# A change to a kernel

A Trainium2 kernel in Tile. Each change is traced through the code before it is run; then its result is given, and at the end why.

## The inputs

From the reference program:

~~~python
D_MODEL = 1024
BATCH = 1
SEQ = 512
DEPTH = 1
D_MIX = D_MODEL
HEAD_DIM = 64
SB_HEADS = 8
SB_WIDTH = SB_HEADS * HEAD_DIM
SG_HEADS = 8
SG_WIDTH = SG_HEADS * HEAD_DIM
D_IN = 3 * SB_WIDTH + 2 * SG_WIDTH
CHUNK = 128
Q_BLOCK = 128
N_GROUPS = 4
EXPERTS_PER_GROUP = 8
TOP_K = 2
D_EXPERT = 512
EPS = 1e-6
kernel_name = "hymba_style_stickbreak_sgmlp_hiermoe"
_drawn_inputs = setup_inputs
def setup_inputs(seed: int = 0) -> dict:
    key = jax.random.key(seed)
    ks = jax.random.split(key, 20)
    f32 = jnp.float32
    nrm = lambda k, shape, s: jax.random.normal(k, shape, f32) * s
    gain = lambda k, shape: 1.0 + 0.02 * jax.random.normal(k, shape, f32)
    L, G, E = DEPTH, N_GROUPS, EXPERTS_PER_GROUP
    return {
        "x": jax.random.normal(ks[0], (BATCH, SEQ, D_MODEL), f32),
        "attn_norm_g": gain(ks[1], (L, D_MODEL)),
        "w_in": nrm(ks[2], (L, D_MODEL, D_IN), D_MODEL ** -0.5),
        "sg_norm_g": gain(ks[3], (L, SG_WIDTH)),
        "w_spatial": nrm(ks[4], (L, SG_HEADS, CHUNK, CHUNK), CHUNK ** -0.5),
        "b_spatial": gain(ks[5], (L, SG_HEADS, CHUNK)),
        "sb_out_norm_g": gain(ks[6], (L, SB_WIDTH)),
        "sg_out_norm_g": gain(ks[7], (L, SG_WIDTH)),
        "w_out": nrm(ks[8], (L, D_MIX, D_MODEL), D_MIX ** -0.5),
        "ffn_norm_g": gain(ks[9], (L, D_MODEL)),
        "w_router_group": nrm(ks[10], (L, D_MODEL, G), D_MODEL ** -0.5),
        "b_router_group": nrm(ks[11], (L, G), 0.01),
        "w_router_expert": nrm(ks[12], (L, G, D_MODEL, E), D_MODEL ** -0.5),
        "b_router_expert": nrm(ks[13], (L, G, E), 0.01),
        "w_gate": nrm(ks[14], (L, G, E, D_MODEL, D_EXPERT), D_MODEL ** -0.5),
        "w_up": nrm(ks[15], (L, G, E, D_MODEL, D_EXPERT), D_MODEL ** -0.5),
        "w_down": nrm(ks[16], (L, G, E, D_EXPERT, D_MODEL), D_EXPERT ** -0.5),
        "final_norm_g": gain(ks[17], (D_MODEL,)),
    }
def setup_inputs(seed=0):
    import zlib
    import numpy as np
    out = dict(_drawn_inputs(seed))
    spreads = {}
    factors = {'sg_norm_g': 5.018,
     'b_spatial': 3.899,
     'sb_out_norm_g': 3.166,
     'sg_out_norm_g': 4.167,
     'ffn_norm_g': 3.012,
     'b_router_group': 4.4,
     'b_router_expert': 4.963,
     'final_norm_g': 2.876}
    for name, (base, spread) in spreads.items():
        noise = np.random.default_rng([zlib.crc32(name.encode()), seed]).standard_normal(out[name].shape)
        drawn = base * np.exp(spread * noise) if base else spread * noise
        out[name] = __import__('jax').numpy.asarray(drawn.astype(out[name].dtype))
    for name, factor in factors.items():
        out[name] = (out[name] * factor).astype(out[name].dtype)
    return out
~~~

## The kernel

This version passes the check below.

~~~python
from contextlib import ExitStack
import concourse.bass as bass
import concourse.tile as tile
from concourse import mybir
from concourse.masks import make_identity
from concourse._compat import with_exitstack
F32 = mybir.dt.float32
F32R = mybir.dt.float32r
BF = mybir.dt.bfloat16
I32 = mybir.dt.int32
AF = mybir.ActivationFunctionType
OP = mybir.AluOpType
AX = mybir.AxisListType
ET = mybir.EngineType
PS = bass.MemoryType.PSUM
DR = bass.MemoryType.DRAM
P = 128
T = 512
NCH = 4
D = 1024
KD = 8
NH = 8
E = 32
F = 512
EPS = 1e-6
BIG = 1.0e30
SLOTS = 96
SL0 = 48
SL2 = 64
SL1 = SLOTS - SL0
R0 = SLOTS - SL2
PAD = 4096.0
NRB = 2
NRC = 0
NSB = 8
NYB = 3
CB = 1
EV = (0, 1)
SPL = (0, 0, 1, 1, 2, 3, 4, 5, 5, 6, 7, 8, 9, 9, 9, 9, 9, 9)
POOLP = ((0, 2), (0, 2), (0,))
@with_exitstack
def layer_kernel(ctx, tc, xr, xT, gT, w_inT, w_inR, sgg, wsT, bsp, sbg, sog, w_out, ffp, ffg, wr, br,
                 w_gate, w_up, w_down, fing, out, dbg=None):
    nc = tc.nc
    dma = nc.sync.dma_start
    def bcast(ap2d, cols):
        return bass.AP(tensor=ap2d.tensor, offset=ap2d.offset, ap=[[0, P], [1, cols]])
    per = ctx.enter_context(tc.tile_pool(name="per", bufs=1))
    split = ctx.enter_context(tc.tile_pool(name="split", bufs=NSB))
    splits = [split] * NSB
    ringa = ctx.enter_context(tc.tile_pool(name="ringa", bufs=2))
    dram = ctx.enter_context(tc.tile_pool(name="dram", bufs=1, space=DR))
    h = per.tile([P, NCH, D], F32, name="h")
    xn_d = dram.tile([T, D], F32, name="xn_d")
    def raw_tile(name, pool=None):
        return (pool or ringa).tile([P, 4096], F32, tag="raw", name=name)
    def next_split():
        splits.append(splits.pop(0))
        return splits[-1]
    def more_splits(n, name):
        pool = ctx.enter_context(tc.tile_pool(name=name, bufs=n, side="right"))
        splits[:0] = [pool] * n
    def split_piece(src, name, pool=False):
        hi, lo = (next_split().tile(list(src.shape), F32R, tag="hi", name=f"{i}_{name}") for i in ("hi", "lo"))
        nc.scalar.copy(hi, src)
        if pool:
            nc.gpsimd.tensor_tensor(lo, src, hi.bitcast(F32), op=OP.subtract)
        else:
            nc.vector.tensor_tensor(lo, src, hi.bitcast(F32), op=OP.subtract)
        return hi, lo
    def mm3(ps, l, r, first, last):
        (lh, ll), (rh, rl) = l, r
        nc.tensor.matmul(ps, lh, rh, start=first, stop=False)
        nc.tensor.matmul(ps, lh, rl, start=False, stop=False)
        nc.tensor.matmul(ps, ll, rh, start=False, stop=last)
    fea_s, feb_s, xtp = ExitStack(), ExitStack(), ExitStack()
    fea = fea_s.enter_context(tc.tile_pool(name="fea", bufs=1))
    feb = feb_s.enter_context(tc.tile_pool(name="feb", bufs=1))
    xt = xtp.enter_context(tc.tile_pool(name="xtp", bufs=1, side="right")).tile([P, KD, T], F32, name="xt")
    gTs = per.tile([P, KD], F32, name="gTs")
    wqk = [raw_tile("wqk0").rearrange("p (b k c) -> p b k c", b=4, k=KD), None, None]
    wrow = [None, None]
    def load_wT(t_, i):
        dma(wqk[t_][:, i], w_inT[:, t_ * 4 + i])
    load_wT(0, 0)
    dma(gTs, gT)
    for k in range(KD):
        dma(xt[:, k], xT[:, k])
        if k == 4:
            load_wT(0, 1)
    for c in range(NCH):
        dma(h[:, c], xr[c * P:(c + 1) * P])
    def load_wR(i):
        wrow[i] = raw_tile(f"wr{i}").rearrange("p (k c) -> p k c", k=KD)
        for k in range(0, KD, 2):
            dma(wrow[i][:, k:k + 2], w_inR[:, i, k:k + 2])
    load_wR(0)
    load_wT(0, 2)
    load_wT(0, 3)
    nc.scalar.preload_act_table_set("natural_log_exp_and_others")
    identf = per.tile([P, P], F32, name="identf")
    make_identity(nc, identf)
    jp = feb.tile([P, P], I32, name="jp")
    nc.gpsimd.iota(jp, pattern=[[1, P]], base=0, channel_multiplier=-1)
    mhalf = per.tile([P, NCH], F32, name="mhalf")
    nc.gpsimd.memset(mhalf, -0.5)
    slotf = per.tile([P, P], F32, name="slotf")
    nc.gpsimd.iota(slotf, pattern=[[1, P]], base=0, channel_multiplier=0, allow_small_or_imprecise_dtypes=True)
    second = per.tile([P, 1], F32, name="second")
    sec = feb.tile([P, P], F32, name="sec")
    nc.gpsimd.iota(sec, pattern=[[1, SL2], [0, 2]], base=R0, channel_multiplier=0,
                   allow_small_or_imprecise_dtypes=True)
    nc.vector.scalar_tensor_tensor(sec, sec, 1.0, identf, op0=OP.mult, op1=OP.mult, accum_out=second)
    tlocf = per.tile([P, 1], F32, name="tlocf")
    nc.gpsimd.iota(tlocf, pattern=[[0, 1]], base=0, channel_multiplier=1, allow_small_or_imprecise_dtypes=True)
    nc.vector.tensor_tensor(second, second, tlocf, op=OP.subtract)
    codes = per.tile([P, NCH], F32, name="codes")
    nc.gpsimd.iota(codes, pattern=[[1, NCH]], base=-32, channel_multiplier=0, allow_small_or_imprecise_dtypes=True)
    tokc = per.tile([P, NCH], F32, name="tokc")
    nc.gpsimd.iota(tokc, pattern=[[P, NCH]], base=-int(PAD), channel_multiplier=1, allow_small_or_imprecise_dtypes=True)
    desc = per.tile([P, 32], F32, name="desc")
    nc.gpsimd.iota(desc, pattern=[[-1, 32]], base=32, channel_multiplier=0, allow_small_or_imprecise_dtypes=True)
    def rsqrt(dst, ms, n, add=EPS):
        nc.vector.tensor_scalar(ms, ms, add, None, op0=OP.add)
        nc.gpsimd.tensor_tensor(dst, ms, mhalf[:, :n], op=OP.pow)
    xhi = fea.tile([P, KD, T], F32R, tag="mh", name="xhi")
    xlo = fea.tile([P, KD, T], F32R, tag="ml", name="xlo")
    def split_T(t_, i):
        return split_piece(wqk[t_][:, i], f"w{t_}_{i}")
    wq0 = split_T(0, 0)
    for k in range(KD):
        nc.scalar.activation(xhi[:, k], xt[:, k], AF.Copy, scale=gTs[:, k:k + 1])
        nc.vector.scalar_tensor_tensor(xlo[:, k], xt[:, k], gTs[:, k:k + 1], xhi[:, k].bitcast(F32),
                                       op0=OP.mult, op1=OP.subtract)
    wk0 = split_T(0, 1)
    identb = feb.tile([P, P], BF, name="identb")
    nc.vector.tensor_copy(identb, identf)
    ucum = feb.tile([P, P], F32R, name="ucum")
    nc.vector.tensor_scalar(ucum, jp, 0.0, -1.0, op0=OP.is_le, op1=OP.mult)
    mones = feb.tile([P, P], F32R, name="mones")
    nc.vector.tensor_scalar(mones, jp, 0.0, -1.0, op0=OP.mult, op1=OP.add)
    cmask = feb.tile([P, P], BF, name="cmask")
    nc.vector.tensor_scalar(cmask, jp, 0.0, -BIG, op0=OP.is_le, op1=OP.mult)
    sggs = per.tile([P, NCH], F32, name="sggs")
    sbgs = per.tile([P, NCH], F32, name="sbgs")
    sogs = per.tile([P, NCH], F32, name="sogs")
    for t_, s_ in ((sggs, sgg), (sbgs, sbg), (sogs, sog)):
        dma(t_, s_)
    ms1 = per.tile([P, NCH], F32, name="ms1")
    rs1 = per.tile([P, NCH], F32, name="rs1")
    vgn = feb.tile([P, NCH, 512], F32, name="vgn")
    uT = feb.tile([P, NCH, T], F32, name="uT")
    sbT = feb.tile([P, NCH, T], F32, name="sbT")
    rsB = feb.tile([P, T], F32, name="rsB")
    xtp.close()
    att, attp, zps = ExitStack(), ExitStack(), ExitStack()
    ap_ = att.enter_context(tc.tile_pool(name="ap", bufs=1, side="right"))
    mp = attp.enter_context(tc.tile_pool(name="mp", bufs=2, space=PS))
    zp = zps.enter_context(tc.tile_pool(name="zp", bufs=2, space=PS))
    vr = ap_.tile([P, NCH, 512], F32, name="vr")
    def proj_T(t_, i, w=None, ps=None):
        w, wl = w or split_T(t_, i)
        if ps is None:
            ps = mp.tile([P, T], F32, tag="mm", name=f"pT{t_}_{i}")
        for k in range(KD):
            mm3(ps, (w[:, k], wl[:, k]), (xhi[:, k], xlo[:, k]), k == 0, k == KD - 1)
        return ps
    def proj_R(i, evac):
        pieces = [split_piece(wrow[i][:, 2 * j:2 * j + 2], f"w{i}_{j}") for j in range(4)]
        for c in range(NCH):
            ps = mp.tile([P, 512], F32, tag="mm", name=f"pR{i}_{c}")
            ts_ = slice(c * P, (c + 1) * P)
            for k in range(KD):
                hi, lo = pieces[k // 2]
                mm3(ps, (xhi[:, k, ts_], xlo[:, k, ts_]), (hi[:, k % 2], lo[:, k % 2]), k == 0, k == KD - 1)
            evac(c, ps)
    OFF = {0: 0, 1: 512, 3: 896, 2: 1024}
    ZW = 1280
    st, QK = {}, {}
    def evac_qk(hp, nm, ps, scale):
        t = ap_.tile([P, T], F32, tag=nm, name=f"{nm}{hp}")
        nc.vector.scalar_tensor_tensor(t, ps, scale, rsB, op0=OP.mult, op1=OP.mult)
        hi = ap_.tile([P, T], F32R, tag=nm + "h", name=f"{nm}h{hp}")
        lo = ap_.tile([P, T], F32R, tag=nm + "l", name=f"{nm}l{hp}")
        nc.scalar.copy(hi, t)
        nc.vector.tensor_tensor(lo, t, hi.bitcast(F32), op=OP.subtract)
        QK[hp, nm] = (hi, lo)
    def proj_qk(hp):
        i = 2 * (hp % 2)
        evac_qk(hp, "q", proj_T(hp // 2, i), 0.125)
        evac_qk(hp, "k", proj_T(hp // 2, i + 1), 1.0)
    def proj_qk0():
        zq = zp.tile([P, 3, T], F32, tag="z", name="zq")
        proj_T(0, 0, wq0, zq[:, 0])
        proj_T(0, 1, wk0, zq[:, 1])
        for c in range(NCH):
            if c % 2 == 0:
                nc.scalar.activation(vgn[:, 2:4].rearrange("p a b -> p (a b)"), h[:, c], AF.Square, scale=1.0 / 32.0, accum_out=ms1[:, c:c + 1])
            else:
                nc.vector.scalar_tensor_tensor(vgn[:, 0:2].rearrange("p a b -> p (a b)"), h[:, c], 1.0 / 1024.0,
                                               h[:, c], op0=OP.mult, op1=OP.mult, accum_out=ms1[:, c:c + 1])
        rsqrt(rs1, ms1, NCH)
        for c in range(NCH):
            nc.tensor.transpose(zq[:, 2, c * P:(c + 1) * P], rs1[:, c:c + 1].to_broadcast([P, P]), identf)
        nc.scalar.copy(rsB, zq[:, 2])
        evac_qk(0, "q", zq[:, 0], 0.125)
        evac_qk(0, "k", zq[:, 1], 1.0)
    def att_qk(hd):
        hp, r0 = hd // 2, (hd % 2) * 64
        z = zp.tile([P, 1536], F32, tag="z", name=f"z{hd}")
        (qh, ql), (kh, kl) = QK[hp, "q"], QK[hp, "k"]
        rs_ = slice(r0, r0 + 64)
        for c in range(NCH):
            zc = z[:, OFF[c]:OFF[c] + T - c * P]
            ks = slice(c * P, (c + 1) * P)
            for n, (kk, qq) in enumerate(((kh, qh), (kh, ql), (kl, qh))):
                nc.tensor.matmul(zc, kk[rs_, ks], qq[rs_, c * P:], start=n == 0 and c != 3, stop=False,
                                 skip_group_check=True)
            nc.tensor.matmul(z[:, OFF[c]:OFF[c] + P], identb, cmask, start=False, stop=True, skip_group_check=True)
        t = ap_.tile([P, ZW], F32, tag="t", bufs=2, name=f"t{hd}")
        hi = ap_.tile([P, ZW], F32R, tag="shi", bufs=2, name=f"shi{hd}")
        lo = ap_.tile([P, ZW], F32R, tag="slo", name=f"slo{hd}")
        zz = z[:, :ZW]
        nc.scalar.activation(t, zz, AF.Abs)
        nc.scalar.activation(t, t, AF.Exp, scale=-1.0)
        nc.scalar.activation(t, t, AF.Ln, bias=1.0)
        nc.vector.scalar_tensor_tensor(t, zz, 0.0, t, op0=OP.max, op1=OP.add)
        nc.vector.tensor_copy(hi, t)
        nc.vector.tensor_tensor(lo, t, hi.bitcast(F32), op=OP.subtract)
        st[hd] = (z, t, hi, lo)
    def att_cum(hd):
        z, t, hi, lo = st[hd]
        for c in range(NCH):
            o = OFF[c]
            for cc in range(c, NCH):
                oo, ww = OFF[cc], T - cc * P
                lhs = ucum if cc == c else mones
                dst = z[:, o + (cc - c) * P:o + (cc - c) * P + ww]
                nc.tensor.matmul(dst, lhs, hi[:, oo:oo + ww], start=False, stop=False, skip_group_check=True)
                nc.tensor.matmul(dst, lhs, lo[:, oo:oo + ww], start=False, stop=cc == NCH - 1,
                                 skip_group_check=True)
        nc.scalar.activation(t, z[:, :ZW], AF.Exp)
    def att_av(hp):
        for c in range(NCH):
            o, w = OFF[c], T - c * P
            for r in range(2):
                hd = 2 * hp + r
                z, t = st[hd][:2]
                nc.tensor.matmul(z[r * 64:r * 64 + 64, c * P:512], vr[:, c, hd * 64:(hd + 1) * 64], t[:, o:o + w],
                                 start=c == 0, stop=c == NCH - 1, skip_group_check=True)
        for r in range(2):
            nc.vector.tensor_copy(sbT[r * 64:r * 64 + 64, hp], st[2 * hp + r][0][r * 64:r * 64 + 64, :512])
    sqs, rsb = {}, {}
    def branch_sq(b, src, hp):
        if hp == 0:
            sqs[b] = feb.tile([P, T], F32, name=f"sq{b}")
            nc.scalar.activation(sqs[b], src[:, hp], AF.Square)
        else:
            t = feb.tile([P, T], F32, tag="sqt", bufs=2, name=f"sqt{b}_{hp}")
            nc.scalar.activation(t, src[:, hp], AF.Square)
            nc.gpsimd.tensor_tensor(sqs[b], sqs[b], t, op=OP.add)
    def branch_split(b, src, g, hp):
        nc.scalar.activation(mh[:, b * 4 + hp], src[:, hp], AF.Copy, scale=g[:, hp:hp + 1])
        nc.vector.scalar_tensor_tensor(ml[:, b * 4 + hp], src[:, hp], g[:, hp:hp + 1],
                                       mh[:, b * 4 + hp].bitcast(F32), op0=OP.mult, op1=OP.subtract)
    def branch_scale(b):
        pm = mp.tile([P, T], F32, tag="mm", name=f"pm{b}")
        for c in range(NCH):
            nc.tensor.matmul(pm[:, c:c + 1], sqs[b][:, c * P:(c + 1) * P], meanc, start=True, stop=True,
                             skip_group_check=True)
        msb = per.tile([P, NCH], F32, name=f"msb{b}")
        nc.vector.tensor_copy(msb, pm[:, :NCH])
        rsb[b] = per.tile([P, NCH], F32, name=f"rb{b}")
        rsqrt(rsb[b], msb, NCH)
    meanc = per.tile([P, 1], F32, name="meanc")
    nc.vector.memset(meanc, 1.0 / 512.0)
    wst = feb.tile([P, NH, P], F32, name="wst")
    bB = feb.tile([P, NCH, P], F32, name="bB")
    proj_qk0()
    proj_R(0, lambda c, ps: nc.scalar.activation(vr[:, c], ps, AF.Copy, scale=rs1[:, c:c + 1]))
    for hp in range(NCH):
        att_qk(2 * hp)
        att_qk(2 * hp + 1)
        att_cum(2 * hp)
        att_cum(2 * hp + 1)
        att_av(hp)
        branch_sq(0, sbT, hp)
        if hp < 3:
            if hp == 1:
                wqk[1] = raw_tile("wqk1").rearrange("p (b k c) -> p b k c", b=4, k=KD)
                for i in range(4):
                    load_wT(1, i)
            proj_qk(hp + 1)
    att.close()
    ringb = ctx.enter_context(tc.tile_pool(name="ringb", bufs=NRB, side="right"))
    more_splits(4, "split2")
    keep = ctx.enter_context(tc.tile_pool(name="keep", bufs=1, side="right"))
    load_wR(1)
    wqk[2] = raw_tile("wqk2").rearrange("p (b k c) -> p b k c", b=4, k=KD)
    for i in range(4):
        load_wT(2, i)
    tril = feb.tile([P, P], F32, name="tril")
    nc.gpsimd.tensor_scalar(tril, jp, 0.0, None, op0=OP.is_ge)
    dma(wst, wsT)
    nc.gpsimd.tensor_tensor(wst, wst, tril[:, None, :].to_broadcast([P, NH, P]), op=OP.mult)
    for r in range(2):
        dma(bB[r * 64:(r + 1) * 64], bass.AP(tensor=bsp.tensor, offset=bsp.offset + r * P,
                                             ap=[[0, 64], [2 * P, NCH], [1, P]]))
    W = {}
    nraw = [0]
    def load_w(e, i):
        t_ = raw_tile(f"r{e}_{i}", rings[nraw[0] % len(rings)])
        nraw[0] += 1
        dma(t_, (w_gate, w_up, w_down)[i][e])
        W.setdefault(e, [None] * 3)[i] = t_
    order = [(0, 0), (0, 1)] + [x for e in range(1, E) for x in ((e, 0), (e - 1, 2), (e, 1))] + [(E - 1, 2)]
    nload = [0]
    def load_next(n=1):
        for x in order[nload[0]:nload[0] + n]:
            load_w(*x)
        nload[0] += n
    rings = [ringb] * NRB + [ringa] * 2
    load_next(NRB)
    msv = per.tile([P, NCH], F32, name="msv")
    rsv = per.tile([P, NCH], F32, name="rsv")
    def ev_vg(c, ps):
        nc.scalar.activation(vgn[:, c], ps, AF.Gelu_apprx_tanh, scale=rs1[:, c:c + 1])
        sq_ = feb.tile([P, T], F32, tag="sqt", bufs=2, name=f"sqv{c}")
        nc.scalar.activation(sq_, vgn[:, c], AF.Square, scale=512.0 ** -0.5, accum_out=msv[:, c:c + 1])
        rsqrt(rsv[:, c:c + 1], msv[:, c:c + 1], 1)
        nc.vector.tensor_scalar(vgn[:, c], vgn[:, c], rsv[:, c:c + 1], None, op0=OP.mult)
    proj_R(1, ev_vg)
    for hp in range(NCH):
        nc.vector.tensor_tensor(uT[:, hp], proj_T(2, hp), rsB, op=OP.mult)
        nc.scalar.activation(uT[:, hp], uT[:, hp], AF.Gelu_apprx_tanh)
    nc.scalar.preload_act_table_set("natural_log_exp_and_others")
    wo = [None, None]
    for b in (0, 1):
        wo[b] = raw_tile(f"wo{b}").rearrange("p (k c) -> p k c", k=NCH)
        for n in range(2):
            dma(wo[b][:, :, n * 512:(n + 1) * 512], w_out[b][:, :, n * 512:(n + 1) * 512])
    mh = fea.tile([P, KD, T], F32R, tag="mh", name="mhi")
    ml = fea.tile([P, KD, T], F32R, tag="ml", name="mlo")
    zps.close()
    wp = ExitStack()
    op_ = wp.enter_context(tc.tile_pool(name="op", bufs=3, space=PS))
    tp = wp.enter_context(tc.tile_pool(name="tp", bufs=1, space=PS))
    rp = wp.enter_context(tc.tile_pool(name="rp", bufs=1, space=PS))
    PW = {}
    def split_wo(b, n, i):
        src = wo[b][:, 2 * i:2 * i + 2, n * 512:(n + 1) * 512]
        PW.setdefault((b, n), []).append(split_piece(src, f"o{b}_{n}_{i}"))
    def wo_mm(ps, b, n, c, *ks):
        ts_ = slice(c * P, (c + 1) * P)
        for k in ks:
            hi, lo = PW[b, n][k // 2]
            mm3(ps, (mh[:, b * 4 + k, ts_], ml[:, b * 4 + k, ts_]), (hi[:, k % 2], lo[:, k % 2]), k == 0, k == 3)
    def wo_add(ps, b, n, c):
        cs = slice(n * 512, (n + 1) * 512)
        nc.vector.scalar_tensor_tensor(h[:, c, cs], ps, rsb[b][:, c:c + 1], h[:, c, cs], op0=OP.mult, op1=OP.add)
    def mix(hp):
        mx = mp.tile([P, T], F32, tag="mm", name=f"mx{hp}")
        for c in range(NCH):
            for r in range(2):
                hd = 2 * hp + r
                nc.tensor.matmul(mx[r * 64:(r + 1) * 64, c * P:(c + 1) * P], vgn[:, c, hd * 64:(hd + 1) * 64],
                                 wst[:, hd], start=True, stop=True, skip_group_check=True)
        tmp = feb.tile([P, T], F32, tag="sqt", bufs=2, name=f"tm{hp}")
        nc.vector.scalar_tensor_tensor(tmp.rearrange("p (c t) -> p c t", c=NCH), mx.rearrange("p (c t) -> p c t", c=NCH),
                                       sggs[:, hp:hp + 1], bB[:, hp, None, :].to_broadcast([P, NCH, P]),
                                       op0=OP.mult, op1=OP.add)
        nc.vector.tensor_tensor(uT[:, hp], uT[:, hp], tmp, op=OP.mult)
    XS, PC, GU, HS, YS, SG, SEL = {}, {}, {}, {}, {}, {}, {}
    def split_w(e, i, *pcs):
        for pc in pcs:
            src = W[e][i][:, pc * 1024:(pc + 1) * 1024].rearrange("p (a c) -> p a c", a=2)
            PC[e, i, pc] = split_piece(src, f"e{e}_{i}_{pc}", pc in POOLP[i])
    early_splits = [(split_wo, 0, 1, 1), (split_wo, 1, 0, 0), (split_wo, 1, 0, 1), (split_wo, 1, 1, 0),
                    (split_wo, 1, 1, 1)]
    early_splits += [(split_w, 0, 0, pc) for pc in range(4)]
    def ahead(u):
        for f_ in early_splits[SPL[u]:SPL[u + 1]]:
            f_[0](*f_[1:])
            if f_ in ((split_wo, 0, 1, 1), (split_wo, 1, 1, 1), (split_w, 0, 0, 3)):
                load_next()
    for n, i in ((0, 0), (0, 1), (1, 0)):
        split_wo(0, n, i)
    manual = ExitStack()
    manual.enter_context(tc.manual_schedule())
    branch_scale(0)
    branch_split(0, sbT, sbgs, 0)
    branch_split(0, sbT, sbgs, 1)
    mix(0)
    branch_split(0, sbT, sbgs, 2)
    mix(1)
    branch_split(0, sbT, sbgs, 3)
    for u in range(8):
        n, c = divmod(u, 4)
        ps = op_.tile([P, 512], F32, tag="o", name=f"o0_{n}_{c}")
        wo_mm(ps, 0, n, c, *range(4))
        if u < 2:
            mix(u + 2)
        if u < 4:
            branch_sq(1, uT, u)
            branch_split(1, uT, sogs, u)
        if u == 5:
            branch_scale(1)
        wo_add(ps, 0, n, c)
        ahead(u)
    feb_s.close()
    more_splits(4, "split3")
    early = ctx.enter_context(tc.tile_pool(name="early", bufs=1, side="right"))
    xg = early.tile([SLOTS, D], F32, name="xg")
    nc.gpsimd.memset(xg, 0.0)
    rws = ExitStack()
    rw = rws.enter_context(tc.tile_pool(name="rw", bufs=1))
    wrs = rw.tile([P, KD, 36], F32, name="wrs")
    dma(wrs, wr)
    ffgs = rw.tile([P, KD], F32, name="ffgs")
    dma(ffgs, ffg)
    brB = rw.tile([P, 36], F32, name="brB")
    dma(brB, bcast(br, 36))
    ffB = rw.tile([P, KD, P], F32, name="ffB")
    dma(ffB, bcast(ffp, D))
    for k in range(KD):
        nc.vector.tensor_scalar(wrs[:, k], wrs[:, k], ffgs[:, k:k + 1], None, op0=OP.mult)
    trib = rw.tile([P, P], BF, name="trib")
    nc.gpsimd.tensor_scalar(trib, slotf, tlocf, None, op0=OP.is_gt)
    onesb = rw.tile([P, P], BF, name="onesb")
    nc.gpsimd.memset(onesb, 1.0)
    def labels(pool, name, *runs, n=P, tag="lab", bufs=1):
        t_ = pool.tile([P, n], F32, tag=tag, bufs=bufs, name=name)
        nc.gpsimd.memset(t_, -1.0)
        o = 0
        for v, w, *m in runs:
            m = m[0] if m else 1
            nc.gpsimd.iota(t_[:, o:o + w * m], pattern=[[1, w], [0, m]], base=v, channel_multiplier=0,
                           allow_small_or_imprecise_dtypes=True)
            o += w * m
        return t_
    lab1 = labels(rw, "lab1", (SL2, R0), (SL0, SL2 - SL0), n=SL1)
    lab2 = ("lab2", (SL0, SL2 - SL0, 2), (0, SL0, 2))
    lab3 = ("lab3", (SL2, R0), (SL0, SL2 - SL0), (0, SL0))
    lg = rp.tile([P, NCH, 36], F32, name="lg")
    pos_ps = rp.tile([P, 160], F32, name="pos_ps")
    sps = mp.tile([P, 64], F32, tag="mm", name="sps")
    msh = rw.tile([P, 2, NCH], F32, name="msh")
    rs2 = per.tile([P, NCH], F32, name="rs2")
    L = rw.tile([P, NCH, 36], F32, name="L")
    G4 = L[:, :, :4]
    gm = rw.tile([P, NCH], F32, name="gm")
    m1 = rw.tile([P, NCH], F32, name="m1")
    m2 = rw.tile([P, NCH], F32, name="m2")
    oab = keep.tile([P, 2, NCH, 32], BF, name="oab")
    code = rw.tile([P, 2, NCH, 2, 32], BF, name="code")
    soh = rw.tile([P, 2, NCH, SL0], BF, name="soh")
    pos = keep.tile([P, 2, NCH], F32, name="pos")
    hT, xn = {}, {}
    def rt(name, *shape, dt=F32):
        return rw.tile([P, *shape], dt, name=name)
    def tred(o, i, op):
        nc.vector.tensor_reduce(o, i, axis=AX.X, op=op)
    def square(c, n):
        sq_ = rw.tile([P, 512], BF, tag="sq", bufs=1, name=f"rsq{c}_{n}")
        nc.scalar.activation(sq_, h[:, c, n * 512:(n + 1) * 512], AF.Square,
                             scale=1.0 / 32.0, accum_out=msh[:, n, c:c + 1])
        if n == 0:
            nc.vector.tensor_scalar(msh[:, 0, c:c + 1], msh[:, 0, c:c + 1], EPS, None, op0=OP.add)
        else:
            rsqrt(rs2[:, c:c + 1], msh[:, 1, c:c + 1], 1, msh[:, 0, c:c + 1])
    def with_gain(c, n, eng):
        if n == 0:
            xn[c] = rw.tile([P, KD, P], F32, tag="xn", bufs=2, name=f"xn{c}")
        ps_ = slice(n * 64, (n + 1) * 64)
        eng.tensor_tensor(xn[c][:, :, ps_], h[:, c, n * 512:(n + 1) * 512].rearrange("t (p k) -> t k p", k=KD),
                          ffB[:, :, ps_], op=OP.mult)
    def store_xn(c):
        nc.scalar.activation(xn[c], xn[c], AF.Copy, scale=rs2[:, c:c + 1])
        dma(xn_d[c * P:(c + 1) * P], xn[c])
    def turn(c, n):
        pt = tp.tile([P, 512], F32, tag="pt", name=f"pt{c}_{n}")
        for k in range(4):
            kk = n * 4 + k
            nc.tensor.transpose(pt[:, k * P:(k + 1) * P], h[:, c, kk * P:(kk + 1) * P], identf)
        hT[c, n] = rw.tile([P, 4, P], F32, tag="hT", bufs=2, name=f"hT{c}_{n}")
        nc.scalar.copy(hT[c, n], pt.rearrange("p (k t) -> p k t", k=4))
    def logits(c, n):
        for k in range(4):
            nc.tensor.matmul(lg[:, c], hT[c, n][:, k], wrs[:, n * 4 + k], start=n == 0 and k == 0,
                             stop=n == 1 and k == 3, skip_group_check=True)
    def first_max(name, val, mx, n):
        sc = rw.tile([P, n], F32, tag=f"sc{n}", bufs=2, name=name + "_s")
        m = rw.tile([P, 1], F32, tag="fm", bufs=4, name=name + "_m")
        nc.vector.scalar_tensor_tensor(sc, val, mx, desc[:, :n], op0=OP.is_equal, op1=OP.mult)
        yield
        tred(m, sc, OP.max)
        yield
        return sc, m
    def route(c):
        c1 = slice(c, c + 1)
        nc.vector.scalar_tensor_tensor(L[:, c], lg[:, c], rs2[:, c1], brB, op0=OP.mult, op1=OP.add)
        yield
        tred(gm[:, c1], G4[:, c], OP.max)
        yield
        sc, m = yield from first_max(f"og{c}", G4[:, c], gm[:, c1], 4)
        pen = rw.tile([P, 4], F32, tag="pen", bufs=2, name=f"pen{c}")
        nc.vector.tensor_scalar(pen, sc, m, -BIG, op0=OP.not_equal, op1=OP.mult)
        yield
        em = rw.tile([P, 32], F32, tag="em", bufs=2, name=f"em{c}")
        nc.vector.tensor_tensor(em.rearrange("p (g e) -> p g e", g=4),
                                L[:, c, 4:].rearrange("p (g e) -> p g e", g=4),
                                pen[:, :, None].to_broadcast([P, 4, 8]), op=OP.add)
        yield
        for w, mx in enumerate((m1, m2)):
            tred(mx[:, c1], em, OP.max)
            yield
            sc, m = yield from first_max(f"o{w}{c}", em, mx[:, c1], 32)
            nc.vector.tensor_scalar(oab[:, w, c], sc, m, None, op0=OP.is_equal)
            yield
            if w == 0:
                nc.vector.scalar_tensor_tensor(em, oab[:, 0, c], -3.0 * BIG, em, op0=OP.mult, op1=OP.add)
                yield
        nc.gpsimd.tensor_scalar(code[:, :, c, 0], oab[:, :, c], tlocf, None, op0=OP.mult)
        nc.gpsimd.tensor_scalar(code[:, :, c, 1], oab[:, :, c], float(c - 32), None, op0=OP.mult)
    def go(n, *gens):
        for _ in range(n):
            for g in gens:
                next(g, None)
    def pos_mm(c):
        ms = [(trib if cc == c else onesb, oab[:, w, cc]) for cc in range(c + 1) for w in range(2)]
        for i, (l_, r_) in enumerate(ms):
            nc.tensor.matmul(pos_ps[:, c * 32:(c + 1) * 32], l_, r_, start=i == 0, stop=i == len(ms) - 1,
                             skip_group_check=True)
    def positions(c):
        for w in range(2):
            jk = rw.tile([P, 32], F32, tag="jk", bufs=2, name=f"jk{c}_{w}")
            nc.vector.scalar_tensor_tensor(jk, pos_ps[:, c * 32:(c + 1) * 32], 1.0, oab[:, w, c], op0=OP.mult,
                                           op1=OP.mult, accum_out=pos[:, w, c:c + 1])
        nc.vector.tensor_tensor(soh[:, :, c], slotf[:, None, :SL0].to_broadcast([P, 2, SL0]),
                                pos[:, :, c:c + 1].to_broadcast([P, 2, SL0]), op=OP.is_equal)
    def onehot(oh, lab, n, sh):
        nc.vector.tensor_tensor(oh[:, :, :n], lab[:, None, :n].to_broadcast([P, 8, n]),
                                sh.rearrange("p w c -> p (w c)")[:, :, None].to_broadcast([P, 8, n]), op=OP.is_equal)
    def shifted(base, pool, name):
        sh = pool.tile([P, 2, NCH], F32, tag="ssh", bufs=1, name=f"ssh{name}")
        nc.vector.tensor_scalar(sh, pos, float(-base), None, op0=OP.add)
        return sh
    def rows_mm(ps, oh, cs, n):
        for c in cs:
            for w in range(2):
                nc.tensor.matmul(ps[:n], oh[:, w, c], code[:, w, c].rearrange("p a e -> p (a e)"),
                                 start=w == 0 and c == 0, stop=w == 1 and c == NCH - 1, skip_group_check=True)
    def rows(ps, name, n):
        tl = rw.tile([P, 32], F32, tag="stl", bufs=1, name=f"stl{name}")
        nc.vector.tensor_scalar(tl[:n], ps[:n, :32], PAD, None, op0=OP.add)
        gi = keep.tile([P, 32], I32, name=f"gi{name}")
        nc.vector.scalar_tensor_tensor(gi[:n], ps[:n, 32:], 128.0, tl[:n], op0=OP.mult, op1=OP.add)
        return gi
    R = [route(c) for c in range(NCH)]
    for u in range(9):
        c, n = divmod(u, 2)
        pc, pn = divmod(u - 1, 2)
        if u < 8:
            ps = op_.tile([P, 512], F32, tag="o", name=f"o1_{n}_{c}")
            wo_mm(ps, 1, n, c, 0, 1)
        if 3 <= u < 8:
            go(14 if u == 7 else 8, R[(u - 3) // 2])
        if u > 0:
            square(pc, pn)
            turn(pc, pn)
            with_gain(pc, pn, nc.vector if u == 8 else nc.gpsimd)
        if u in (5, 7):
            pos_mm((u - 5) // 2)
        if u == 5:
            positions(0)
        if u < 8:
            wo_mm(ps, 1, n, c, 2, 3)
            wo_add(ps, 1, n, c)
        if u > 0:
            logits(pc, pn)
        if u in (3, 5, 7):
            store_xn((u - 3) // 2)
        if u == 6:
            rows_mm(sps, soh, (0,), SL0)
        ahead(u + 8)
    go(8, R[2])
    store_xn(3)
    pos_mm(2)
    positions(1)
    positions(2)
    rows_mm(sps, soh, (1, 2), SL0)
    go(16, R[3])
    pos_mm(3)
    for c in range(NCH):
        for w in range(2):
            nc.tensor.matmul(pos_ps[:, 128:160], onesb, oab[:, w, c], start=c == 0 and w == 0,
                             stop=c == NCH - 1 and w == 1, skip_group_check=True)
    positions(3)
    rows_mm(sps, soh, (3,), SL0)
    GI = [rows(sps, "a", SL0)]
    def gather(e, part):
        n, o = ((SL0, SL1), (SL1, 0))[part]
        gi = GI[part]
        nc.gpsimd.indirect_dma_start(out=xg[o:o + n], out_offset=None, in_=xn_d,
                                     in_offset=bass.IndirectOffsetOnAxis(ap=gi[:n, e:e + 1], axis=0),
                                     bounds_check=T - 1, oob_is_err=False)
    counts = {}
    def count(e, en):
        if (e, en) not in counts:
            counts[e, en] = nc.values_load(cnt[:1, e:e + 1], engines=[en], min_val=0, max_val=T)
        return counts[e, en]
    def over(e):
        with tc.If(count(e, ET.Pool) > SL0):
            gather(e, 1)
    gather(0, 0)
    split_w(0, 1, 0, 1)
    cnt = keep.tile([P, 33], I32, name="cnt")
    nc.vector.tensor_copy(cnt[:, :32], pos_ps[:, 128:160])
    gb = tp.tile([P, 64], F32, tag="pt", name="spsb")
    onehot(soh.rearrange("p w c s -> p (w c) s"), lab1, SL1, pos)
    rows_mm(gb, soh, range(NCH), SL1)
    GI.append(rows(gb, "b", SL1))
    over(0)
    gd = rt("gd", NCH, 4)
    nc.vector.tensor_tensor(gd, G4, gm[:, :, None].to_broadcast([P, NCH, 4]), op=OP.subtract)
    ge = rt("ge", NCH, 4)
    nc.scalar.activation(ge, gd, AF.Exp)
    gs = rt("gs", NCH)
    tred(gs, ge, OP.add)
    dd = rt("dd", NCH)
    nc.vector.tensor_tensor(dd, m2, m1, op=OP.subtract)
    rr = rt("rr", NCH)
    nc.scalar.activation(rr, dd, AF.Exp)
    cw = keep.tile([P, 2, NCH], F32, name="cw")
    den = rt("den", NCH)
    nc.vector.scalar_tensor_tensor(den, rr, 1.0, gs, op0=OP.add, op1=OP.mult)
    nc.vector.reciprocal(cw[:, 0], den)
    nc.vector.tensor_tensor(cw[:, 1], cw[:, 0], rr, op=OP.mult)
    cmx = rt("cmx", 1)
    tred(cmx, pos_ps[:, 128:160], OP.max)
    nc.vector.tensor_copy(cnt[:, 32:33], cmx)
    two = keep.tile([P, 32], F32, name="two")
    nc.vector.tensor_scalar(two, pos_ps[:, 128:160], float(SL2), None, op0=OP.is_le)
    rsel = keep.tile([P, 32], F32, name="rsel")
    nc.vector.tensor_scalar(rsel, two, second, tlocf, op0=OP.mult, op1=OP.add)
    wp.close()
    attp.close()
    rws.close()
    fea_s.close()
    mo = ctx.enter_context(tc.tile_pool(name="mo", bufs=1))
    tokf = mo.tile([P, T], mybir.dt.int16, name="tokf")
    nc.gpsimd.iota(tokf, pattern=[[1, T]], base=0, channel_multiplier=0)
    cf = mo.tile([P, 8, 2, 32], F32, name="cf")
    for w in range(2):
        for i, v in enumerate((tokc, cw[:, w])):
            nc.vector.tensor_tensor(cf[:, w * NCH:(w + 1) * NCH, i], oab[:, w],
                                    v[:, :, None].to_broadcast([P, NCH, 32]), op=OP.mult)
    def slot_tables(ps, oh):
        for i in range(8):
            nc.tensor.matmul(ps, oh[:, i], cf[:, i].rearrange("p a e -> p (a e)"), start=i == 0, stop=i == 7)
    psg = ctx.enter_context(tc.tile_pool(name="psg", bufs=2, space=PS))
    psm = ctx.enter_context(tc.tile_pool(name="psm", bufs=6, space=PS))
    def bank(name, *shape):
        return psm.tile([P, *shape], F32, tag="m", name=name)
    def parts(xs, x):
        nc.scalar.copy(xs[:, :, :SLOTS, 0], x)
        nc.vector.tensor_tensor(xs[:, :, :SLOTS, 1], x, xs[:, :, :SLOTS, 0].bitcast(F32), op=OP.subtract)
    xs2 = [mo.tile([P, KD, P, 2], F32R, name=f"xs_{i}") for i in range(2)]
    hs1 = mo.tile([P, 4, P, 2], F32R, name="hs")
    for t_ in (*xs2, hs1):
        nc.vector.tensor_scalar(t_[:, :, SLOTS:].rearrange("p k s a -> p k (s a)"),
                                identf[:, None, :2 * R0].to_broadcast([P, t_.shape[1], 2 * R0]), 0.0, None,
                                op0=OP.mult)
    def prep(e):
        xs = xs2[e % 2]
        for n in range(2):
            px = bank(f"px{e}_{n}", 4, SLOTS)
            for k in range(4):
                kk = 4 * n + k
                nc.tensor.transpose(px[:, k], xg[:, kk * P:(kk + 1) * P], identf[:SLOTS, :SLOTS])
            ks = slice(4 * n, 4 * n + 4)
            parts(xs[:, ks], px)
        XS[e] = xs
        SEL[e] = mo.tile([P, SLOTS], F32, tag="sel", bufs=2, name=f"sel{e}")
        nc.vector.tensor_scalar(SEL[e], slotf[:, :SLOTS], rsel[:, e:e + 1], None, op0=OP.is_equal)
    def product(e, blocks, first, last):
        mm = nc.tensor.matmul
        with tc.If(count(e, ET.PE) > SL2) as cmp:
            for (x, hi, lo, ps), f_, l_ in zip(blocks, first, last):
                mm(ps, x[:, :, 0], hi, start=f_, stop=False, skip_group_check=True)
                mm(ps, x[:, :, 0], lo, start=False, stop=False, skip_group_check=True)
                mm(ps, x[:, :, 1], hi, start=False, stop=l_, skip_group_check=True)
        with cmp.Else():
            for (x, hi, lo, ps), f_, l_ in zip(blocks, first, last):
                xa = x[:, R0:SLOTS].rearrange("p s a -> p (s a)")
                mm(ps, xa, hi, start=f_, stop=False, skip_group_check=True)
                mm(ps, xa, lo, start=False, stop=l_, skip_group_check=True)
    def gate_up(e, i):
        ps = GU[e, i] = psg.tile([P, F], F32, tag="gu", name=f"gu{e}_{i}")
        product(e, [(XS[e][:, k], PC[e, i, k // 2][0][:, k % 2], PC[e, i, k // 2][1][:, k % 2], ps)
                    for k in range(KD)], [k == 0 for k in range(KD)], [k == KD - 1 for k in range(KD)])
    def evac(e, i):
        SG[e, i] = mo.tile([P, 4, P], F32, tag="sg", name=f"sg{e}_{i}")
        (nc.scalar.copy, nc.vector.tensor_copy)[EV[i]](SG[e, i], GU[e, i].rearrange("s (p j) -> s j p", j=4))
    def turned(e, i):
        ft = bank(f"ft{e}_{i}", 4, SLOTS)
        for j in range(4):
            nc.tensor.matmul(ft[:, j], SG[e, i][:, j], SEL[e], start=True, stop=True, skip_group_check=True)
        return ft
    def act_gate(e):
        g = mo.tile([P, 4, SLOTS], F32, tag="g", name=f"g{e}")
        nc.scalar.activation(g, turned(e, 0), AF.Silu)
        SG[e] = g
    def act_up(e):
        t_ = SG[e]
        nc.vector.tensor_tensor(t_, turned(e, 1), SG[e], op=OP.mult)
        parts(hs1, t_)
    def down(e):
        YS[e] = [bank(f"y{e}_{n}", 512) for n in range(2)]
        b = [(j, n) for j in range(4) for n in range(2)]
        product(e, [(hs1[:, j], PC[e, 2, j][0][:, n], PC[e, 2, j][1][:, n], YS[e][n]) for j, n in b],
                [j == 0 for j, _ in b], [j == 3 for j, _ in b])
    def results(e):
        yh = mo.tile([P, D], F32R, tag="yh", bufs=NYB, name=f"yh{e}")
        yl = mo.tile([P, D], F32R, tag="yl", bufs=NYB, name=f"yl{e}")
        for n in range(2):
            cs = slice(n * 512, (n + 1) * 512)
            nc.scalar.activation(yh[:, cs], YS[e][n], AF.Copy, scale=tab[:, 1, e:e + 1])
            nc.vector.scalar_tensor_tensor(yl[:, cs], YS[e][n], tab[:, 1, e:e + 1], yh[:, cs].bitcast(F32),
                                           op0=OP.mult, op1=OP.subtract)
        YS[e] = (yh, yl)
    OHT = {}
    def target(e):
        OHT[e] = mo.tile([P, T], F32R, tag="oh", bufs=2, name=f"oh{e}")
        nc.vector.tensor_scalar(OHT[e], tokf, tab[:, 0, e:e + 1], None, op0=OP.is_equal)
    def add_rows(ps, e, u, first, last):
        (yh, yl), oh = YS[e], OHT[e]
        c, n = divmod(u, 2)
        for i, y in enumerate((yh, yl)):
            nc.tensor.matmul(ps, oh[:, c * P:(c + 1) * P], y[:, n * 512:(n + 1) * 512], start=first and i == 0,
                             stop=last and i == 1)
    def into_h(ps, u):
        c, n = divmod(u, 2)
        cs = slice(n * 512, (n + 1) * 512)
        nc.vector.tensor_tensor(h[:, c, cs], ps, h[:, c, cs], op=OP.add)
    def combine(es, *units):
        for u in units:
            ps = bank(f"cb{es[0]}_{u}", 512)
            for e in es:
                add_rows(ps, e, u, e == es[0], e == es[-1])
            into_h(ps, u)
    tab = keep.tile([P, 2, 32], F32, name="tab")
    def tables():
        tabd = mo.tile([P, 2, 32], F32, name="tabd")
        ohf = mo.tile([P, 8, P], F32, tag="yh", bufs=NYB, name="ohf")
        pst = [bank(f"pst{i}", 2, 32) for i in range(2)]
        for i, lab in enumerate((lab3, lab2)):
            onehot(ohf, labels(mo, *lab, tag="oh", bufs=2), P, pos)
            slot_tables(pst[i].rearrange("p a e -> p (a e)"), ohf)
        nc.vector.tensor_copy(tab, pst[0])
        nc.vector.tensor_tensor(tabd, pst[1], tab, op=OP.subtract)
        nc.vector.tensor_tensor(tabd, tabd, two[:, None, :].to_broadcast([P, 2, 32]), op=OP.mult)
        nc.vector.tensor_tensor(tab, tab, tabd, op=OP.add)
        nc.vector.tensor_scalar(tab[:, 0], tab[:, 0], PAD, None, op0=OP.add)
    def big(e, nm, gi, tf):
        wg, wu, wd = W[e]
        xg2 = split.tile([P, D], F32, tag="hi", name=f"xg2{nm}")
        nc.gpsimd.memset(xg2, 0.0)
        nc.gpsimd.indirect_dma_start(out=xg2, out_offset=None, in_=xn_d,
                                     in_offset=bass.IndirectOffsetOnAxis(ap=gi[:, e:e + 1], axis=0),
                                     bounds_check=T - 1, oob_is_err=False)
        x2 = split.tile([P, KD, P], F32, tag="hi", name=f"x2{nm}")
        for n in range(2):
            px = bank(f"p2{nm}_{n}", 4, P)
            for k in range(4):
                kk = 4 * n + k
                nc.tensor.transpose(px[:, k], xg2[:, kk * P:(kk + 1) * P], identf)
            nc.vector.tensor_copy(x2[:, 4 * n:4 * n + 4], px)
        pg = []
        for i, w in enumerate((wg, wu)):
            wk = w.rearrange("p (k f) -> p k f", k=KD)
            ps = psg.tile([P, F], F32, tag="gu", name=f"g2{nm}_{i}")
            for k in range(KD):
                nc.tensor.matmul(ps, x2[:, k], wk[:, k], start=k == 0, stop=k == KD - 1)
            pg.append(ps)
        g2 = mo.tile([P, 4, P], F32, tag="sg", name=f"gg{nm}")
        nc.scalar.activation(g2, pg[0].rearrange("s (p j) -> s j p", j=4), AF.Silu)
        nc.vector.tensor_tensor(g2, pg[1].rearrange("s (p j) -> s j p", j=4), g2, op=OP.mult)
        ft = bank(f"f2{nm}", 4, P)
        for j in range(4):
            nc.tensor.transpose(ft[:, j], g2[:, j], identf)
        h2 = mo.tile([P, 4, P], F32, tag="g", name=f"h2{nm}")
        nc.vector.tensor_copy(h2, ft)
        wdk = wd.rearrange("p (j c) -> p j c", j=4)
        y2 = split.tile([P, D], F32, tag="hi", name=f"y2{nm}")
        for n in range(2):
            ps = bank(f"yy{nm}_{n}", 512)
            for j in range(4):
                nc.tensor.matmul(ps, h2[:, j], wdk[:, j, n * 512:(n + 1) * 512], start=j == 0, stop=j == 3)
            nc.scalar.activation(y2[:, n * 512:(n + 1) * 512], ps, AF.Copy, scale=tf[:, 1, e:e + 1])
        oh = split.tile([P, T], F32, tag="hi", name=f"o2{nm}")
        nc.vector.tensor_scalar(oh, tokf, tf[:, 0, e:e + 1], None, op0=OP.is_equal)
        for c in range(NCH):
            for n in range(2):
                cs = slice(n * 512, (n + 1) * 512)
                ps = bank(f"c2{nm}_{c}_{n}", 512)
                nc.tensor.matmul(ps, oh[:, c * P:(c + 1) * P], y2[:, cs], start=True, stop=True)
                nc.vector.tensor_tensor(h[:, c, cs], ps, h[:, c, cs], op=OP.add)
    split_w(0, 1, 2)
    prep(0)
    split_w(0, 1, 3)
    load_next()
    gather(1, 0)
    over(1)
    for e in range(E + 1):
        due = ((e - 3, e - 2), range(4)) if e % 2 else ((e - 4, e - 3), range(4, 8))
        es, units = due if e > 2 else ((), ())
        if e > 0:
            evac(e - 1, 1)
            if e < E:
                split_w(e, 0, 2, 3)
                load_next()
        if e < E:
            gate_up(e, 0)
        if e > 0:
            split_w(e - 1, 2, 0, 1)
        if e < E:
            evac(e, 0)
        if e == 0:
            tables()
            gate_up(e, 1)
        if e > 0:
            act_up(e - 1)
            split_w(e - 1, 2, 2, 3)
            load_next()
        if e + 1 < E:
            prep(e + 1)
            if e + 2 < E:
                gather(e + 2, 0)
                over(e + 2)
        if e < E:
            act_gate(e)
        cb = CB if e < E else 3
        combine(es, *units[:cb])
        if e > 0:
            down(e - 1)
        if 0 < e < E:
            split_w(e, 1, 0, 1)
        combine(es, *units[cb:])
        if e > 0 and e % 2 == 0:
            target(e - 2)
            target(e - 1)
        if 0 < e < E:
            split_w(e, 1, 2, 3)
            load_next()
        if e > 0:
            results(e - 1)
        if 0 < e < E:
            gate_up(e, 1)
        if e + 1 < E:
            split_w(e + 1, 0, 0, 1)
    manual.close()
    EN = [ET.PE, ET.Activation, ET.DVE, ET.Pool, ET.SP]
    n_max = nc.values_load(cnt[:1, 32:33], engines=EN, min_val=0, max_val=T)
    with tc.If(n_max > SLOTS):
        tabs = []
        tfs = mo.tile([P, 4, 2, 32], F32, tag="yh", bufs=NYB, name="tfs")
        gis = mo.tile([P, 4, 32], I32, tag="yl", bufs=NYB, name="gis")
        for j in range(4):
            oh2 = split.tile([P, 8, P], F32, tag="hi", name=f"oh2{j}")
            onehot(oh2, slotf, P, shifted(SLOTS + P * j, mo, f"x{j}"))
            ps = bank(f"pt2{j}", 2, 32)
            slot_tables(ps.rearrange("p a e -> p (a e)"), oh2)
            tf, gi = tfs[:, j], gis[:, j]
            nc.vector.tensor_copy(tf, ps)
            nc.vector.tensor_scalar(tf[:, 0], tf[:, 0], PAD, None, op0=OP.add)
            nc.vector.tensor_copy(gi, tf[:, 0])
            tabs.append((gi, tf))
        for e in range(E):
            n_e = nc.values_load(cnt[:1, e:e + 1], engines=EN, min_val=0, max_val=T)
            with tc.If(n_e > SLOTS):
                for i in range(3):
                    load_w(e, i)
                big(e, f"{e}_0", *tabs[0])
                for j in range(1, 4):
                    with tc.If(n_e > SLOTS + j * P):
                        big(e, f"{e}_{j}", *tabs[j])
    finB = split.tile([P, D], F32, tag="hi", name="finB")
    dma(finB, bcast(fing, D))
    last = []
    for u in range(8):
        last.append(bank(f"cl{u}", 512) if u < 6 else psg.tile([P, F], F32, tag="gu", name=f"cl{u}"))
        add_rows(last[u], E - 2, u, True, False)
    for u in range(8):
        add_rows(last[u], E - 1, u, False, True)
        into_h(last[u], u)
    ms3 = per.tile([P, NCH, 2], F32, name="ms3")
    rs3 = per.tile([P, NCH], F32, name="rs3")
    for c in range(NCH):
        o = split.tile([P, D], F32, tag="hi", name=f"o{c}")
        for n in range(2):
            cs = slice(n * 512, (n + 1) * 512)
            nc.scalar.activation(o[:, cs], h[:, c, cs], AF.Square, scale=1.0 / 32.0, accum_out=ms3[:, c, n:n + 1])
        nc.vector.tensor_scalar(ms3[:, c, :1], ms3[:, c, :1], ms3[:, c, 1:], EPS, op0=OP.add, op1=OP.add)
        nc.gpsimd.tensor_tensor(rs3[:, c:c + 1], ms3[:, c, :1], mhalf[:, :1], op=OP.pow)
        nc.vector.scalar_tensor_tensor(o, h[:, c], rs3[:, c:c + 1], finB, op0=OP.mult,
                                                           op1=OP.mult)
        dma(out[c * P:(c + 1) * P], o)
def lay_out(x, attn_norm_g, w_in, sg_norm_g, w_spatial, b_spatial, sb_out_norm_g, sg_out_norm_g, w_out,
            ffn_norm_g, w_router_group, b_router_group, w_router_expert, b_router_expert,
            w_gate, w_up, w_down, final_norm_g):
    import numpy as np
    c = np.ascontiguousarray
    def cols(v, n):
        return c(v.reshape(n, P).T)
    xs = x.reshape(T, D)
    wr = np.concatenate([w_router_group[0]] + [w_router_expert[0, g] for g in range(4)], axis=1)
    br = np.concatenate([b_router_group[0], b_router_expert[0].reshape(-1)])
    return {
        "xr": c(xs),
        "xT": c(xs.T.reshape(KD, P, T).transpose(1, 0, 2)),
        "gT": cols(attn_norm_g[0], KD),
        "w_inT": c(w_in[0].reshape(KD, P, 20, P).transpose(1, 2, 0, 3)[:, [0, 4, 1, 5, 2, 6, 3, 7, 12, 13, 14, 15]]),
        "w_inR": c(w_in[0].reshape(KD, P, 5, 512).transpose(1, 2, 0, 3)[:, [2, 4]]),
        "sgg": cols(sg_norm_g[0], NCH),
        "wsT": c(w_spatial[0].transpose(2, 0, 1)),
        "bsp": c(b_spatial[0]),
        "sbg": cols(sb_out_norm_g[0], NCH),
        "sog": cols(sg_out_norm_g[0], NCH),
        "w_out": c(w_out[0].reshape(2, NCH, P, D).transpose(0, 2, 1, 3)),
        "ffp": c(ffn_norm_g[0].reshape(P, KD).T.reshape(1, D)),
        "ffg": cols(ffn_norm_g[0], KD),
        "wr": c(wr.reshape(KD, P, 36).transpose(1, 0, 2)),
        "br": c(br.reshape(1, 36)),
        "w_gate": c(w_gate.reshape(E, P, KD * F)),
        "w_up": c(w_up.reshape(E, P, KD * F)),
        "w_down": c(w_down.reshape(E, P, 4 * D)),
        "fing": c(final_norm_g.reshape(1, D)),
    }
_OUT = (1, 512, 1024)
def kernel(**inputs):
    import numpy as np
    import concourse.bacc as bacc
    from concourse.bass_utils import run_bass_kernel_spmd
    nc = bacc.Bacc("TRN2", target_bir_lowering=False, num_devices=1)
    arrays = lay_out(**{k: np.asarray(v) for k, v in inputs.items()})
    aps = {k: nc.dram_tensor(k, a.shape, mybir.dt.from_np(a.dtype), kind="ExternalInput").ap()
           for k, a in arrays.items()}
    res = nc.dram_tensor("res", (T, D), F32, kind="ExternalOutput").ap()
    with tile.TileContext(nc) as tc:
        layer_kernel(tc, **aps, out=res)
    r = run_bass_kernel_spmd(nc, [arrays], core_ids=[0])
    return r.results[0]["res"].reshape(_OUT)
~~~

## The check

Each version is built for the chip and then run in the instruction-level simulator with its race detector on. The run must end, and the outputs must be finite and agree with the reference within bounds. A version can fail by a data race, a semaphore race, a deadlock, NaN or inf, wrong values, a read of memory that it has not written, or a refusal by the build. The simulator fills memory that was never written with NaN and refuses most reads of bytes that still belong to an earlier tile. Tile gives a tile its slot at its first write; tiles of one tag take their slots in the order in which the code first writes them, while other ready work may be reordered; a deadlock over slots is found when the kernel is built.

## Change 1, to the kernel above

~~~diff
--- before.py
+++ after.py
@@ -59,7 +59,7 @@
         return splits[-1]
     def more_splits(n, name):
         pool = ctx.enter_context(tc.tile_pool(name=name, bufs=n, side="right"))
-        splits[:0] = [pool] * n
+        splits.extend([pool] * n)
     def split_piece(src, name, pool=False):
         hi, lo = (next_split().tile(list(src.shape), F32R, tag="hi", name=f"{i}_{name}") for i in ("hi", "lo"))
         nc.scalar.copy(hi, src)
~~~

### Trace

1. The diff has one hunk, in `more_splits`: `splits[:0] = [pool] * n` becomes `splits.extend([pool] * n)`. The new pool is queued behind the old entries instead of in front. It touches the order in which `next_split` picks slots of tag "hi" in `split` (8 slots), `split2` (4) and `split3` (4). No shape, PSUM bank or index changes.

2. Space: all pieces are 1024 four-byte elements per partition (4 KiB), for example `wqk[t_][:, i]` and `wrow[i][:, 2 * j:2 * j + 2]`. The pools open at the same lines with the same counts, so the totals do not move.

3. Rotation: `splits.append(splits.pop(0))` then `return splits[-1]` takes the head and moves it to the back. Before the first call all entries are `split`, so the phase there does not matter. Call tiles after `more_splits(4, "split2")` number 0, 1, 2, and so on. The old list gave 4 of `split2`, then 8 of `split`. The new list is 8 of `split`, then 4 of `split2`.

4. First transition: does losing the immediate four slots hurt? `proj_R(1, ev_vg)` makes 4 pieces, tiles 0-7, all in `split`. They need the slots of the last attention projections, whose matmuls in `proj_qk` come earlier in the code. `proj_T(2, hp)` takes 8-15: 8-11 in `split2`, 12-15 over tiles 0-3 of `proj_R(1)`, whose matmuls also come earlier. The three `split_wo(0, n, i)` take 16-21: 16-19 in `split` over 4-7, 20-21 in `split2` over 8-9. All these readers come earlier, so this stretch closes.

5. First manual loop, u = 0..7, with `SPL` = 0,0,1,1,2,3,4,5,5: `ahead(1)` makes wo(0,1,1), tiles 22-23 in `split2`. `ahead(3)` makes wo(1,0,0), tiles 24-25; `ahead(4)` wo(1,0,1), 26-27; `ahead(5)` wo(1,1,0), 28-29; `ahead(6)` wo(1,1,1), 30-31. Tiles 24-31 fill all eight slots of `split`. They overwrite 12-19; of these 16-19 are wo(0,0,*), read by `wo_mm(ps, 0, n, c, ...)` at u = 0..3. Writes at u = 5 and 6 come after those reads. No fault here.

6. `more_splits(4, "split3")`: 32 tiles have been taken, and 32 mod 12 = 8, so the list reads four `split2`, eight `split`, and now four `split3` at the back. In the old form the four `split3` entries stood first.

7. Second loop: `ahead(u + 8)` gives split_w(0,0,0) at u = 0 (`SPL` 5 to 6), tiles 32-33 in `split2` over 20-21, wo(0,1,0). At u = 1, split_w(0,0,1) takes 34-35 over 22-23, wo(0,1,1). Both old tiles were last read at u = 7 of the first loop. These two close.

8. At u = 2, `ahead(10)` runs `early_splits[7:8]`, split_w(0,0,2): tiles 36-37 from `split`. Is any of its eight slots free? Its occupants are 24-31, the whole of wo branch 1. Tile 36 takes over 24, wo(1,0,0). `wo_mm(ps, 1, n, c, 0, 1)` with `c, n = divmod(u, 2)` reads the n = 0 pieces at u = 0, 2, 4, 6 and the n = 1 pieces at u = 1, 3, 5, 7. So none is released before u = 6. In the old order 32-35 took `split3`, 36-37 landed on 20-21 and 38-39 on 22-23, all finished.

9. Can the write simply wait? `manual.enter_context(tc.manual_schedule())` is open, so the written order is taken as the issue order; its implementation is not printed. The write is `nc.scalar.copy(hi, src)`, and the Trainium skill's PSUM page gives the ScalarE queue as strict FIFO. Behind it at u = 3 stands `nc.scalar.copy(hT[c, n], ...)` in `turn(1, 0)`. On TensorE, `logits(1, 0)` of u = 3 reads that `hT`, and it precedes the `wo_mm` of u = 4 and u = 6 that would free wo(1,0,0). The tensor engine page states that matmuls start and complete in program order. Hence ScalarE waits for the u = 6 matmuls, TensorE waits at u = 3 for ScalarE, and the cycle is closed.

10. Direct uses: `big`, `oh2`, `finB` and the final `o` tiles take `split` directly after `manual.close()`, when earlier pieces have all their readers written. They add no fault.

11. Weighing: the slot cycle at u = 2 does not depend on data or timing under the written order. Only a scheduler free to move the split behind u = 6 would escape it. Slot waits prevent overwriting live bytes, so wrong values or stale reads are not expected. The forecast is a deadlock over the `split` slots, most likely found at build time.

Verdict before the run: it deadlocks (chance of passing: 7 in 100).

### Result

The version deadlocked.

~~~text
DeadlockException: Deadlock detected!
Tile hi_e0_0_2_1713 (needed by I-1715, InstTensorCopy from kernel.py::65) is waiting for a slot of tag 'hi' of pool 'split' (bufs=8); all of that tag's slots are held by hi_o1_0_0_1498, hi_o1_0_1_1516, hi_o1_1_0_1544, hi_o1_1_1_1562, lo_o1_0_0_1499, lo_o1_0_1_1517, lo_o1_1_0_1545, lo_o1_1_1_1563.
If the tiles on a line above must be live at the same time, raise bufs= for their tag or give some of them another tag.
  line 950, in kernel: with tile.TileContext(nc) as tc:
~~~

## Trying a fix

Step 8 found it: waiting `hi_e0_0_2_1713` is tile 36, InstTensorCopy `I-1715` is its `nc.scalar.copy(hi, src)` at line 65, and the eight holders, hi and lo of `o1_0_0` to `o1_1_1`, are tiles 24-31 in `split` (bufs=8). Tiles 36-39 need `split3`.

~~~diff
--- before.py
+++ after.py
@@ -410,4 +410,5 @@
     feb_s.close()
     more_splits(4, "split3")
+    splits[4:] = splits[12:] + splits[4:12]
     early = ctx.enter_context(tc.tile_pool(name="early", bufs=1, side="right"))
     xg = early.tile([SLOTS, D], F32, name="xg")
~~~

The list becomes four finished `split2` entries, four empty `split3`, then eight `split`. Tiles 32-39 avoid the live branch 1 pieces; tile 40 comes after the loop that reads them. From there each slot returns after 16 tiles, as in the passing kernel. The new pool still joins behind queued entries. Pool sizes and totals stay. The remaining risk is the fixed index 4, which rests on 32 earlier calls, and a fault later than the first deadlock. Chance of passing: 93 in 100.

The patched version passed the check.

The run confirms that the deadlock is gone and that no second fault followed in the check; the patched version was not run on a chip. The patch cures the fault. It gives up part of the change: `split3` still queues behind `split2`, but now ahead of the eight `split` entries. The index 4 fits a list whose head stands at the four `split2` entries, as it does after the 32 tiles taken between the openings of `split2` and `split3`; another count of tiles can need another index.

## Why change 1 failed

The rule, which comes from the message and the code's order, is that a new tile waits while earlier tiles hold every slot of its tag, so at least one of them must have last readers that do not depend on its write. The in-order ScalarE and TensorE queues come from the skill's PSUM and tensor engine pages. Before the change, the prepended `split3` took 32-35, so 36-39 fell on finished tiles 20-23.

On a chip. The build stops while the instructions are being ordered, so no program exists and nothing reaches a chip.

The trace in hindsight. The forecast of the trace was right. Steps 8 and 9 decided it and hold: step 8 names the pieces that fill the pool, and step 9 gives the cycle through `hT` and `logits(1, 0)`. Step 9 took the written order as the issue order, with the scheduler's implementation not printed; the deadlock agrees with that and settles step 11's doubt whether a scheduler might move the split. The message names the waiting tile and the holders, not the `hT` link, so that link comes from the code. The patched version changes only the order at the opening of `split3` and passes, which bears out step 8.

To carry over. When a change reorders a list of pools that tiles rotate through, number the tiles and check, for each new write that finds all slots of its tag taken, that some holder's last readers do not wait on that write, directly or through an in-order queue. In a manual schedule, readers written before the new write meet this. Check the position of every later insertion too, because here only where `split3` enters decides the case.
